# A change to a kernel

A Trainium2 kernel in raw Bass. Each change is traced through the code before it is run; then its result is given, and at the end why.

## The inputs

From the reference program:

~~~python
D_MODEL = 1024
BATCH = 1
SEQ = 1024
DEPTH = 1
HEAD_DIM = 64
Q_BLOCK = 128
CONV_WIDTH = 3
CONV_CH = 256
DSA_HEADS = 4
IDX_HEADS = 4
IDX_DIM = 64
DSA_TOPK_MAX = 256
FOX_HEADS = 4
SWA_HEADS = 4
SWA_KV_HEADS = 2
WINDOW = 128
N_BRANCH = 4
BRANCH_WIDTH = 256
D_FF = -(-8 * D_MODEL // (3 * 256)) * 256
RMS_EPS = 1e-6
N_MOD = 6
IN_SIZES = (
    CONV_CH, CONV_CH, CONV_CH,
    DSA_HEADS * HEAD_DIM, HEAD_DIM, HEAD_DIM,
    IDX_HEADS * IDX_DIM, IDX_DIM, IDX_HEADS,
    FOX_HEADS * HEAD_DIM, FOX_HEADS * HEAD_DIM, FOX_HEADS * HEAD_DIM, FOX_HEADS,
    SWA_HEADS * HEAD_DIM, SWA_KV_HEADS * HEAD_DIM, SWA_KV_HEADS * HEAD_DIM,
    N_BRANCH * D_MODEL,
)
IN_WIDTH = sum(IN_SIZES)
kernel_name = "hybrid_gated_parallel_mixers"
_drawn_inputs = setup_inputs
def setup_inputs(seed: int = 0) -> dict:
    key = jax.random.key(seed)
    ks = jax.random.split(key, 16)
    nrm = lambda k, shape, s: jax.random.normal(k, shape, jnp.float32) * s
    return {
        "x": nrm(ks[0], (BATCH, SEQ, D_MODEL), 1.0),
        "c": nrm(ks[1], (BATCH, D_MODEL), 1.0),
        "w_ada": nrm(ks[2], (DEPTH, D_MODEL, N_MOD * D_MODEL), 0.5 * D_MODEL ** -0.5),
        "b_ada": nrm(ks[3], (DEPTH, N_MOD * D_MODEL), 0.02),
        "norm_g": 1.0 + nrm(ks[4], (DEPTH, 4, D_MODEL), 0.05),
        "w_in": nrm(ks[5], (DEPTH, D_MODEL, IN_WIDTH), D_MODEL ** -0.5),
        "conv_w": nrm(ks[6], (DEPTH, CONV_WIDTH, CONV_CH), CONV_WIDTH ** -0.5),
        "fox_bias": 2.0 + nrm(ks[7], (DEPTH, FOX_HEADS), 0.5),
        "swa_sinks": nrm(ks[8], (DEPTH, SWA_HEADS), 0.5),
        "w_branch": nrm(ks[9], (DEPTH, N_BRANCH, BRANCH_WIDTH, D_MODEL), BRANCH_WIDTH ** -0.5),
        "w_o": nrm(ks[10], (DEPTH, D_MODEL, D_MODEL), D_MODEL ** -0.5),
        "w_gate": nrm(ks[11], (DEPTH, D_MODEL, D_FF), D_MODEL ** -0.5),
        "w_up": nrm(ks[12], (DEPTH, D_MODEL, D_FF), D_MODEL ** -0.5),
        "w_down": nrm(ks[13], (DEPTH, D_FF, D_MODEL), D_FF ** -0.5),
    }
def setup_inputs(seed=0):
    import zlib
    import numpy as np
    out = dict(_drawn_inputs(seed))
    spreads = {}
    factors = {'fox_bias': 2.905, 'swa_sinks': 8.0}
    for name, (base, spread) in spreads.items():
        noise = np.random.default_rng([zlib.crc32(name.encode()), seed]).standard_normal(out[name].shape)
        drawn = base * np.exp(spread * noise) if base else spread * noise
        out[name] = __import__('jax').numpy.asarray(drawn.astype(out[name].dtype))
    for name, factor in factors.items():
        out[name] = (out[name] * factor).astype(out[name].dtype)
    return out
~~~

## The kernel

This version passes the check below. Parts that the changes do not touch are left out, as marked.

~~~python
from contextlib import ExitStack, contextmanager
import concourse.bass as bass
from concourse import mybir
F32 = mybir.dt.float32
F32R = mybir.dt.float32r
BF16 = mybir.dt.bfloat16
ALU = mybir.AluOpType
ACT = mybir.ActivationFunctionType
P = 128
D = 1024
L = 1024
KT = D // P
TT = L // P
HALF = 512
HD = 64
HEADS = 4
BW = 256
BT = BW // P
# ... lines 19 to 21 left out
TOPK = min(256, L // 4)
KB0 = TOPK // P
WINDOW = 128
EPS = 1e-6
SCORE_ROUNDS, SWA_ROUNDS = 3, (5, 7)
BIG = 1e30
TAKEN = -3e38
# ... lines 29 to 36 stand in the diff
PIECES = (0, 3, 1, 5, 2, 4)
SLOTS = 6
OPERANDS, STEPS = 18, 14
STEP_BANK = (0, 1, 0, 1, 2, 3, 1)
STEP_NEW = (True, True, False, False, True, True, True)
# ... lines 42 to 48 left out
U_FOX, U_SWA, U_DSA = 0, HEADS * TT, HEADS * TT + TT
O_FOX, O_SWA, O_DSA = 0, 2 * TT, 3 * TT
MIX0 = 1
class Order:
    def __init__(self, eng, sem):
        self.eng, self.sem, self.base, self.k = eng, sem, 0, 0
# ... lines 55 to 63 left out
    def loop(self, n, per):
        start = self.base + self.k
        with self.eng.Fori(0, n) as i:
# ... lines 67 to 70 left out
def build(nc, x, w_z, w_v, w_gates, w_o, w_ffn, w_ada, cols, rows, per_head, consts, window_bias, distance, out):
    with ExitStack() as ctx:
        def sb(name, shape, dt=F32):
            return ctx.enter_context(nc.sbuf_tensor(name, shape, dt))
        def sem(name):
            return ctx.enter_context(nc.semaphore(name))
        h_t = sb("h_t", [P, 2, KT, L], F32R)
        w_t_at = nc.sbuf_base
        h_t_at = w_t_at - 2 * KT * L * 4
        w_t = sb("w_t", [P, 2, 2, GT], F32R)
        y_t_at = nc.sbuf_base
        y_t = sb("y_t", [P, 2, 2, BT, L], F32R)
        raw = sb("raw", [P, 2, GT])
        region_a_at = nc.sbuf_base
        region_a = sb("region_a", [P, 8 * L])
        region_b_at = nc.sbuf_base
        region_b = sb("region_b", [P, 8 * L])
        region_c_at = nc.sbuf_base
        region_c = sb("region_c", [P, 2 * L])
        region_d_at = nc.sbuf_base
        region_d = sb("region_d", [P, L])
# ... lines 92 to 110 left out
        stack_a = nc.alloc_sbuf_tensor_at("stack_a", [P, 4, L], F32R, offset=region_a_at)
        odd_lo = nc.alloc_sbuf_tensor_at("odd_lo", [P, L], F32R, offset=region_d_at)
        wide_a = nc.alloc_sbuf_tensor_at("wide_a", [P, 8, L], F32R, offset=region_a_at)
        wide_b = nc.alloc_sbuf_tensor_at("wide_b", [P, 4, 4, HALF], F32R, offset=region_b_at)
        slot_c = nc.alloc_sbuf_tensor_at("slot_c", [P, L], F32R, offset=region_c_at)
        h_f = nc.alloc_sbuf_tensor_at("h_f", [P, 2, KT, L], F32, offset=h_t_at)
        w_f = nc.alloc_sbuf_tensor_at("w_f", [P, 4 * GT], F32, offset=w_t_at)
        y_f = nc.alloc_sbuf_tensor_at("y_f", [P, 2, 2, BT, L], F32, offset=y_t_at)
        ya_back = nc.alloc_sbuf_tensor_at("ya_back", [P, BT, L], F32, offset=y_t_at + BT * L * 4)
        ps = ctx.enter_context(nc.psum_tensor("ps", [P, 8, HALF], F32))
        ya_dram = nc.dram_tensor("ya_dram", (P, BT, L), F32, kind="Internal").ap()
        key_dram = nc.dram_tensor("key_dram", (HD, 2, L), F32, kind="Internal").ap()
        mix_dram = nc.dram_tensor("mix_dram", (P, KT, L), F32, kind="Internal").ap()
        x1_dram = nc.dram_tensor("x1_dram", (P, TT, D), F32, kind="Internal").ap()
# ... lines 125 to 135 left out
        conv_z = region_a[:, 4 * L:4 * L + L + 2]
# ... lines 137 to 142 left out
        raw_v = region_b[:, TT * VN:TT * VN + KT * VN]
        ada_raw = [region_b[:, i * D:(i + 1) * D] for i in range(3)]
        ada_sum2 = region_b[:, TT * VN:TT * VN + 4 * D].rearrange("p (c n) -> p c n", c=4)
        x1 = region_b[:, :].rearrange("p (t n) -> p t n", t=8)
# ... lines 147 to 152 stand in the diff
        prj = region_d[:, HALF:L]
        act2 = [sig, prj]
        def y_hi(buf):
            return y_t[:, buf, 0]
        def y_lo(buf):
            return y_t[:, buf, 1]
        vw = y_t[:, :, :, :, :].rearrange("p a b c n -> p (a b c n)")
        vw_hi_flat, vw_lo_flat = vw[:, 0:KT * VN], vw[:, 4 * L:4 * L + KT * VN]
        vw_hi, vw_lo = (v.rearrange("p (k n) -> p k n", k=KT) for v in (vw_hi_flat, vw_lo_flat))
        vw_half = [slice(i * KT // 2 * VN, (i + 1) * KT // 2 * VN) for i in range(2)]
        ys = [vw[:, i * L:(i + 1) * L] for i in range(8)]
        lo_c, lo_d = [region_c[:, i * L:(i + 1) * L] for i in range(2)], region_d[:, :]
        stacks = {T_IDX: ("q", (ys[0], ys[1]), (lo_c[0], lo_c[0])),
                  T_IDX + 1: ("q", (ys[2], ys[3]), (lo_c[1], lo_c[1])),
                  T_IDX + 2: ("keys of two", (ys[4], ys[6]), (ys[5], ys[7])),
                  T_FOX: ("q", (stack_a[:, 0], stack_a[:, 1]), (lo_d, lo_d)),
# ... lines 169 to 181 stand in the diff
        slot_hi, slot_lo = [s[:, 0:HALF] for s in slot_of], [s[:, HALF:L] for s in slot_of]
        slot_f = [w_f[:, n * L + HALF:(n + 1) * L] for n in range(SLOTS - 1)] + [region_c[:, HALF:L]]
        raw_at = [raw[:, 0, 0:D], raw[:, 1, 0:D], region_d[:, :]]
        def h_block(kh, half):
# ... lines 186 to 191 left out
        t1, t1_f = b12, tuple(h_f[:, a, 0:4, HALF:L] for a in range(2))
# ... lines 193 to 204 left out
        def operand(n):
# ... lines 206 to 211 left out
            src = raw_at[b if s in (4, 5) else a]
            return src[:, HALF:L] if s in (2, 4, 6) else src[:, 0:HALF]
# ... lines 214 to 217 left out
        rows_of = [slice(0, HD), slice(HD, P)]
        def lo_halves(T):
            return 2 * sum(t < T for t in stack_order)
# ... lines 221 to 244 left out
        s_zf = sem("s_zf")
        s_z_lo = sem("s_z_lo")
        s_moved = {T: sem(f"s_moved{T}") for T in stacks }
        s_lo_odd = sem("s_lo_odd")
        s_lo_even = sem("s_lo_even")
        s_key_out = sem("s_key_out")
        s_key_in = sem("s_key_in")
# ... lines 252 to 276 left out
        s_table = sem("s_table")
        s_ys_hi = sem("s_ys_hi")
        s_ys = sem("s_ys")
        s_mix = sem("s_mix")
        s_row_sums = sem("s_row_sums")
# ... lines 282 to 287 stand in the diff
        s_oroot = sem("s_oroot")
        s_x1 = sem("s_x1")
        s_silu2 = sem("s_silu2")
# ... lines 291 to 318 left out
        fox_units = [("fox", b, 2 * pair + j) for pair in range(2) for b in reversed(range(TT)) for j in range(2)]
        swa_units = [("swa", b, None) for b in range(TT)]
        dsa_units = [("dsa", b, h) for b in reversed(range(TT)) for h in range(HEADS)]
        units = fox_units + swa_units + dsa_units
        def group_of(u):
            kind, b, h = units[u]
            if kind == "fox":
                return O_FOX + h // 2 * TT + TT - 1 - b, h % 2 == 0, h % 2 == 1
            if kind == "swa":
# ... lines 328 to 331 left out
        def group_turned(u, y):
            kind, b, h = units[u]
            src = group_bank(u)[:, BW:2 * BW].rearrange("p (c n) -> p c n", c=BT)
            q = slice(b * P, (b + 1) * P)
            if kind == "fox":
                return y[:, h // 2, q], src[:, 0]
            return y[:, :, q], src
# ... lines 339 to 343 left out
        def z_dest(T, half):
            c = slice(half * HALF, (half + 1) * HALF)
            if T < T_FOX:
                return z[:, (0, 1, 2, 3, 0, 2)[T - T_CONV], c], 1.0
            if T < T_AFS:
# ... lines 349 to 352 left out
        def stack_scale(T):
            return HD ** -0.5 if stacks[T][0] == "q" and T >= T_FOX else 1.0
        def stack_parts(T):
            _, hi, lo = stacks[T]
            return list(zip(rows_of, hi, lo))
        def score_units(n):
            every = [(b, h) for b in range(KB0, TT) for h in range(HEADS)]
            last = 2 * (T_FOX - T_CONV) - 5
# ... lines 361 to 367 stand in the diff
        afs = [("A", T_AFS), ("F", T_AFS + KT), ("S", T_AFS + 2 * KT)]
        block = ctx.enter_context(nc.Block())
        @block.sync
        def _(sp):
# ... lines 372 to 374 left out
            def ada_load(n, chunk, k):
                if n >= 3:
                    sp.wait_ge(s_ada_used, n - 2)
                src = w_ada[chunk, k] if k < KT else rows[chunk // 3:chunk // 3 + 1, :].partition_broadcast(P)
                sp.dma_start(ada_raw[n % 3], src).then_inc(s_ada[n % 3], 16)
            def tile_load(T, src, i=0, step=0):
                if T >= 2:
                    sp.wait_ge(s_w_lo, T - 1 + i * step)
                sp.dma_start(raw[:, T % 2, 0:src.shape[-1]], src).then_inc(s_raw[T % 2], 16)
# ... lines 384 to 394 left out
            for T in range(T_AFS):
                tile_load(T, w_z[T])
                if T == T_CONV + 2:
                    sp.wait_ge(s_z_lo, lo_halves(T_CONV))
                    for i, place in enumerate((stacks[T_IDX + 2][1][1], stacks[T_IDX + 2][2][1])):
                        sp.dma_start(key_dram[:, i, :], place[rows_of[1]].bitcast(F32)).then_inc(s_key_out, 16)
                if T == T_FOX:
# ... lines 402 to 404 left out
            for j in range(2):
                tile_load(T_AFS + j, w_gates[j])
            sp.wait_ge(s_logit, U_SWA)
            sp.dma_start(region_d[:, :], window_bias).then_inc(s_table, 16)
            sp.wait_ge(s_of, O_SWA)
# ... lines 410 to 427 stand in the diff
                sp.wait_ge(s, n)
                sp.dma_start(z[:, dt], mix_dram[:, dt, :]).then_inc(s_refill[dt >= 4], 16)
            for row in range(2):
                sp.dma_start(g_row[row], rows[2 + row:3 + row, :].partition_broadcast(P)).then_inc(s_rows, 16)
            for k in range(KT):
                for late in range(ADA_CUT[k], ADA_CUT[k + 1]):
                    ada_load(2 * KT + late, *ADA_LATE[late])
                T = T_GD + 2 + k
                tile_load(T, w_gates[3 * KT + T - T_GD] if T < T_WO else w_o[T - T_WO])
            for T in range(T_WO + 2, T_FFN):
                tile_load(T, w_o[T - T_WO])
# ... lines 439 to 442 left out
            for j, m in enumerate(FFN_FIRST):
# ... lines 444 to 447 left out
                tile_load(T_FFN + j, w_ffn[m])
# ... lines 449 to 469 left out
            with sp.Fori(1, FG - 1) as i:
# ... lines 471 to 481 left out
        def _(pe):
# ... lines 483 to 486 left out
            def tile_half(o, slot, half, k0=0, n=KT, m_hi=h_hi, m_lo=h_lo, read=None, between=None):
                for k in range(n):
# ... lines 489 to 492 left out
                    if read is not None:
                        mm.then_inc(read, 1)
                    if between is not None:
                        between(k)
# ... lines 497 to 538 left out
            def z_half(T, half):
# ... lines 540 to 542 left out
                if e >= 2:
                    pe.wait_ge(s_zf, e - 1)
                if T - 1 in stacks:
                    pe.wait_ge(s_z_lo, lo_halves(T - 1) + half + 1)
                tile_half(ps[:, half, :], T % 2, half).then_inc(s_z, 1)
            def z_group(T0, n):
                for T in range(T0, T0 + n):
                    z_half(T, 0)
                    z_half(T, 1)
            def wo_part(t, half, k):
                hi, lo = wo_at[k]
                tok, c = slice(t * P, (t + 1) * P), slice(half * HALF, (half + 1) * HALF)
                mm = product(ps[:, WO_BANK[t] + half, :], h_hi[:, k, tok], h_lo[:, k, tok], hi[:, c], lo[:, c],
# ... lines 556 to 572 left out
            z_group(T_IDX, T_CONV - T_IDX)
            for n in range(2 * (T_FOX - T_CONV)):
                z_half(T_CONV + n // 2, n % 2)
                for r, b, h in score_units(n):
                    if r == 0:
                        pe.wait_ge(s_z_lo, lo_halves(T_CONV))
                        for T in range(T_IDX, T_CONV):
                            pe.wait_ge(s_moved[T], 32)
# ... lines 581 to 598 left out
            def logits(u):
                kind, b, h = units[u]
# ... lines 601 to 604 left out
                if kind == "swa":
# ... lines 606 to 610 left out
                else:
                    if u == U_DSA + 2:
                        pe.wait_ge(s_moved[T_DSA + 1], 32)
                    if kind == "fox":
                        Tq, keys_of = T_FOX + h // 2, fox_keys[h // 2]
                    else:
                        Tq, keys_of = T_DSA + h // 2, dsa_keys
                    masked = kind == "fox" or b < KB0
# ... lines 619 to 623 left out
                            mm = pe.matmul(o[:, q], ident_b[:, :], tri_b[:, :], start=False, stop=True,
                                           skip_group_check=True)
                mm.then_inc(s_logit, 1)
            def turn(u):
# ... lines 628 to 633 stand in the diff
                blocks = [2 * hh + c for hh in range(HEADS) for c in ((0, 1) if b else (1,))] \
                    if kind == "swa" else range(b + 1)
                for c in blocks:
                    mm = pe.transpose(ps[:, c // 4, (c % 4) * P:(c % 4 + 1) * P],
                                      lg[u % 2][:, c * P:(c + 1) * P], ident)
                mm.then_inc(s_t, 1)
            def values(u):
                kind, b, h = units[u]
# ... lines 642 to 646 left out
                if kind == "swa":
                    cs = (0, 1) if b else (1,)
                    parts = [(hh, [(2 * hh + c, b - 1 + c, VS + hh // 2 * HD) for c in cs]) for hh in range(HEADS)]
                elif kind == "fox":
# ... lines 651 to 653 left out
                for col, terms in parts:
                    for n, (c, block_, v0) in enumerate(terms):
# ... lines 656 to 658 left out
            def turn_out(u):
                g, _, last = group_of(u)
# ... lines 661 to 663 left out
                for c in range(1 if units[u][0] == "fox" else BT):
# ... lines 665 to 667 left out
            def attention(u0, n, gate=None):
# ... lines 669 to 688 left out
                for _ in beside:
                    pass
            def gate_beside(T):
                if T is None:
                    for _ in range(5):
# ... lines 694 to 703 left out
            def gate_first(T, buf):
                for half in range(2):
                    tile_half(ps[:, 2 + half, :], T % 2, half, KT, BT, y_hi(buf), y_lo(buf)).then_inc(s_z, 1)
            z_group(T_FOX, 2)
            forget_sums(0)
            z_group(T_FOX + 2, 2)
            pe.wait_ge(s_forget, 2)
            pe.wait_ge(s_moved[T_FOX], 32)
            pe.wait_ge(s_moved[T_FOX + 2], 32)
# ... lines 713 to 716 left out
            z_group(T_SWA, 1)
            forget_sums(2)
            z_group(T_SWA + 1, 2)
            pe.wait_ge(s_forget, 4)
            pe.wait_ge(s_zf, 2 * T_AFS)
            pe.wait_ge(s_moved[T_FOX + 1], 32)
            pe.wait_ge(s_moved[T_FOX + 3], 32)
            pe.wait_ge(s_lo_odd, 64)
            pe.wait_ge(s_lo_even, 32)
            attention(U_FOX + 2 * TT, 2 * TT + TT, T_AFS)
            pe.wait_ge(s_pt, U_DSA)
            pe.wait_ge(s_of, O_DSA)
            def gate_tile(T, buf, i=0, read=None, between=None):
# ... lines 730 to 735 stand in the diff
            def gate_pairs(T0, buf, n=KT // 2):
                with pe.Fori(0, n) as i:
                    for j in range(2):
                        gate_tile(T0 + j, buf, i)
            pe.wait_ge(s_ya, 1)
            gate_first(T_AFS, 0)
            gate_tile(T_AFS + 1, 0)
# ... lines 743 to 759 stand in the diff
                                   start=True, stop=True)
                mm.then_inc(s_row_sums, 1)
            pe.wait_ge(s_ada_used, ADA_G1)
            row_sums(0)
            def column_sums(k):
                for c in range(2):
                    mm = pe.matmul(ps[:, 7, c * KT + k:c * KT + k + 1], ada_sum2[:, 1 + c, k * P:(k + 1) * P],
# ... lines 767 to 773 stand in the diff
                if k == 0:
                    pe.wait_ge(s_g_row, 1)
                    for half in range(2):
                        wo_part(2, half, k)
                    for half in range(2):
                        pe.wait_ge(s_zf, 2 * T_WO - 1 + half)
# ... lines 780 to 813 left out
            def first_half(j, half):
# ... lines 815 to 817 left out
                if j >= 2:
                    hi, lo = wide_a[:, 2 * (j - 2)], wide_a[:, 2 * (j - 2) + 1]
                else:
                    hi, lo = w_t[:, (T_FFN + j) % 2, 0], w_t[:, (T_FFN + j) % 2, 1]
                c = slice(half * HALF, (half + 1) * HALF)
                for k in range(KT):
                    w = slice(k * P, (k + 1) * P)
                    mm = product(ps[:, 2 * up + n % 2, :], hi[:, w], lo[:, w], h_hi[:, k, c], h_lo[:, k, c],
# ... lines 826 to 845 left out
            def step(i, g, s):
# ... lines 847 to 859 left out
                hi, lo, new = slot_hi[n % SLOTS], slot_lo[n % SLOTS], STEP_NEW[s]
                for k in range(KT // 2):
                    w = slice(k * P, (k + 1) * P)
                    mm = product(ps[:, 4 * g + STEP_BANK[s], :], hi[:, w], lo[:, w], m_hi[:, k], m_lo[:, k],
# ... lines 864 to 903 left out
            with pe.Fori(1, FG - 1) as i:
# ... lines 905 to 907 left out
        def _(act):
            order = Order(act, act_order)
            def split_hi(T, i=0, step=0, n=None):
                act.wait_ge(s_raw[T % 2], 16 * (T // 2 + 1) + i * (8 * step))
                if T >= 2:
                    act.wait_ge(s_z, 2 * (T - 1) + i * (2 * step))
                n = n or width(T)
                act.activation(w_t[:, T % 2, 0, 0:n], raw[:, T % 2, 0:n], ACT.Copy).then_inc(s_w_hi, 1)
            def z_half(T, half):
                if half == 0:
                    split_hi(T + 1)
                act.wait_ge(s_z, 2 * T + half + 1)
                if T in stacks:
                    c = slice(half * HALF, (half + 1) * HALF)
                    if T == T_FOX and half == 0:
                        act.wait_ge(s_conv, BT)
                    if T == T_FOX + 2 and half == 0:
                        act.wait_ge(s_key_out, 32)
                    for rows_, dst, _ in stack_parts(T):
                        ins = act.activation(dst[rows_, c], ps[rows_, half, :], ACT.Copy, scale=stack_scale(T))
                    ins.then_inc(s_zf, 1)
# ... lines 929 to 933 left out
                dst, scale = z_dest(T, half)
                act.activation(dst, ps[:, half, :], ACT.Copy, scale=scale).then_inc(s_zf, 1)
            def z_group(T0, n):
                for T in range(T0, T0 + n):
                    z_half(T, 0)
                    z_half(T, 1)
# ... lines 940 to 948 left out
            def square_sum(src, col, squares):
                order.then_wait(act.activation(squares, src, ACT.Square, accum_out=stat[:, col:col + 1]))
# ... lines 951 to 973 left out
            for t in range(1, TT + 1):
# ... lines 975 to 978 left out
                if t == 3:
                    split_hi(0)
# ... lines 981 to 987 left out
            z_group(T_IDX, T_CONV - T_IDX)
            for half in range(2 * (T_FOX - T_CONV)):
# ... lines 990 to 996 left out
            z_group(T_FOX, T_SWA - T_FOX)
            def group_hi(u):
                g, _, last = group_of(u)
# ... lines 1000 to 1006 stand in the diff
                g, first, _ = group_of(u)
                s = u % 2
                act.wait_ge(s_neg, u + 1)
                if first and g >= 4:
                    act.wait_ge(s_y_tok, g - 3)
                if kind == "swa":
# ... lines 1013 to 1017 left out
                else:
                    w = lg[s][:, 0:(b + 1) * P]
                    col = h % 2 if kind == "fox" else h
                    act.activation(w, w, ACT.Exp, bias=neg[:, s, 0:1],
                                   accum_out=den[:, g % 4, col:col + 1]).then_inc(s_exp, 1)
            def attention(u0, n):
                end = u0 + n
                exponentials(u0)
                for u in range(u0, end):
                    kind, b, h = units[u]
                    if u + 1 < end:
                        exponentials(u + 1)
# ... lines 1030 to 1035 stand in the diff
                    else:
                        dst, src = pt[u % 2][:, 0:(b + 1) * P], bank[:, 0:(b + 1) * P]
                    act.activation(dst, src, ACT.Copy).then_inc(s_pt, 1)
                    if u >= u0 + 2:
# ... lines 1040 to 1044 left out
            z_group(T_SWA, T_AFS - T_SWA)
            attention(U_FOX + 2 * TT, 2 * TT + TT)
            act.wait_ge(s_ya_in, 16 * BT)
            act.activation(y_hi(0), ya_back[:, :, :], ACT.Copy).then_inc(s_ya_hi, 1)
            def gate_tile(T, m, i=0, halves=(0, 1), bank=0):
                for half in halves:
                    act.wait_ge(s_z, i * 4 + (2 * T + half + 1))
                    act.wait_ge(s_mix, i * 4 + (MIX0 + m + half))
                    act.activation(sig, ps[:, bank + half, :], ACT.Sigmoid)
                    act.activation(prj, ps[:, 2 + half, :], ACT.Copy).then_inc(s_zf, 1)
            def gate_pairs(T0, m0, n=KT // 2):
                with act.Fori(0, n) as i:
                    for j in range(2):
                        split_hi(T0 + j + 1, i, 2, GT)
                        gate_tile(T0 + j, m0 + 2 * j, i)
            def wo_hi(k):
                T = T_WO + k
                act.wait_ge(s_raw[T % 2], 16 * (T // 2 + 1))
                if 2 <= k < 4:
                    act.wait_ge(s_z, 2 * T_WO)
                if k >= 4:
                    act.wait_ge(s_mix_lo, 2 * (k - 4) + 1)
                act.activation(wo_at[k][0], raw[:, T % 2, 0:D], ACT.Copy).then_inc(s_w_hi, 1)
            def mix_hi(dt):
                act.wait_ge(s_mix, MIX0 + 6 * KT + 2 * (dt + 1))
                act.wait_ge(s_h_read, dt + 1)
                act.activation(h_hi[:, dt], z[:, dt], ACT.Copy).then_inc(s_mix_hi, 1)
            def gate_pairs_begun(T0, m0, n=KT // 2):
                split_hi(T0 + 1, n=GT)
                gate_tile(T0, m0, bank=4)
                split_hi(T0 + 2, n=GT)
                gate_tile(T0 + 1, m0 + 2)
                gate_pairs(T0 + 2, m0 + 4, n - 1)
# ... lines 1078 to 1085 stand in the diff
            gate_tile(T_WO - 2, 8 * KT - 4)
            wo_hi(0)
            wo_hi(1)
            gate_tile(T_WO - 1, 8 * KT - 2, halves=(0,))
            for k in range(4):
                mix_hi(k)
            gate_tile(T_WO - 1, 8 * KT - 2, halves=(1,))
# ... lines 1093 to 1099 left out
            def first_split(j):
# ... lines 1101 to 1104 left out
                dst = w_t[:, T % 2, 0, 0:D] if j < 2 else wide_a[:, 2 * (j - 2)]
                act.activation(dst, raw[:, T % 2, 0:D], ACT.Copy).then_inc(s_w_hi, 1)
            first_split(0)
            first_split(1)
            def o_root(t):
                act.wait_ge(s_z, 2 * (T_WO + t + 1))
# ... lines 1111 to 1179 left out
            def a_hi(i, v):
                act.wait_ge(s_act, count(i, 4, v + 1))
                act.activation(quarter(y_hi(0), *LATE[v]), quarter(act_lo, *LATE[v]), ACT.Copy).then_inc(s_act_hi, 1)
# ... lines 1183 to 1215 left out
            def first_a_hi(n):
                act.wait_ge(s_a, n + 1)
                act.activation(y_hi(0)[:, n % 2, n // 2 * HALF:(n // 2 + 1) * HALF], act2[n % 2],
# ... lines 1219 to 1249 left out
            with act.Fori(1, FG - 1) as i:
# ... lines 1251 to 1257 left out
        def _(pool):
            order = Order(pool, pool_order)
            pool.memset(eps[:, :], EPS).then_inc(s_mix, 1)
            def split_lo(T, i=0, step=0, n=None):
                n = n or width(T)
                pool.wait_ge(s_w_hi, T + 1 + i * step)
                pool.tensor_tensor(w_t[:, T % 2, 1, 0:n], raw[:, T % 2, 0:n],
                                   w_t[:, T % 2, 0, 0:n].bitcast(F32), ALU.subtract).then_inc(s_w_lo, 1)
# ... lines 1266 to 1275 left out
            for t in range(TT):
                h_lo_part(2 * t)
                h_lo_part(2 * t + 1)
                if t == 2:
                    split_lo(0)
            def stack_moves(T):
                kind, hi, lo = stacks[T]
                if kind == "k":
                    pool.wait_ge(s_zf, 2 * T + 2)
                    moves = [(hi[i], hi[i], i) for i in range(2)]
                else:
                    pool.wait_ge(s_z_lo, lo_halves(T) + 2)
                    moves = [(hi[0], lo[0], 0), (hi[1], lo[1], 1)] if kind == "q" else [(p, p, 0) for p in (hi[0], lo[0])]
                for dst, src, i in moves:
                    pool.dma_start(dst[rows_of[1 - i]], src[rows_of[i]]).then_inc(s_moved[T], 16)
            def lo_moves(pair):
                T = T_FOX + 2 + pair
                lo = stacks[T][2][0]
                pool.wait_ge(s_z_lo, lo_halves(T) + 2)
                if pair == 0:
                    pool.wait_ge(s_moved[T_FOX + 1], 32)
                else:
                    pool.wait_ge(s_logit, 2 * TT)
                for half_rows in rows_of:
                    pool.dma_start(odd_lo[half_rows], lo[rows_of[1]]).then_inc(s_lo_odd, 16)
                pool.wait_ge(s_lo_odd, 32 * (pair + 1))
                pool.dma_start(lo[rows_of[1]], lo[rows_of[0]]).then_inc(s_lo_even, 16)
            for T in range(1, T_AFS + 1):
                split_lo(T)
                if T - 1 in s_moved:
                    stack_moves(T - 1)
                if T - 1 in (T_FOX + 2, T_FOX + 3):
                    lo_moves(T - 1 - T_FOX - 2)
            def gate_tile(T, dt, first, i=0):
                for half in range(2):
                    c = slice(half * HALF, (half + 1) * HALF)
                    pool.wait_ge(s_zf, i * 4 + (2 * T + half + 1))
                    mix = z[:, i * 2 + dt, c]
                    if first:
                        pool.tensor_tensor(mix, sig, prj, ALU.mult).then_inc(s_mix, 1)
                    else:
                        order.then_wait(pool.tensor_tensor(sig, sig, prj, ALU.mult))
                        pool.tensor_tensor(mix, mix, sig, ALU.add).then_inc(s_mix, 1)
            def gate_pairs(T0, first, n=KT // 2):
                with order.loop(n, 0 if first else 4) as i:
                    for j in range(2):
                        split_lo(T0 + j + 1, i, 2, GT)
                        gate_tile(T0 + j, j, first, i)
            def wo_lo(k):
                T = T_WO + k
                hi, lo = wo_at[k]
# ... lines 1327 to 1329 left out
                pool.tensor_tensor(lo, raw[:, T % 2, 0:D], hi.bitcast(F32), ALU.subtract).then_inc(s_w_lo, 1)
            pool.wait_ge(s_ya_hi, 1)
            pool.tensor_tensor(y_lo(0), ya_back[:, :, :], y_hi(0).bitcast(F32), ALU.subtract).then_inc(s_ya, 1)
            gate_pairs(T_AFS, True)
            pool.wait_ge(s_ys_hi, 1)
            pool.tensor_tensor(y_lo(0), y_s, y_hi(0).bitcast(F32), ALU.subtract).then_inc(s_ys, 1)
# ... lines 1336 to 1352 stand in the diff
                    pool.wait_ge(s_refill[0], 48)
                gate_tile(T_GD + j, j, False)
            pool.wait_ge(s_refill[1], 64)
            with order.loop(KT // 2 - 2, 4) as i:
                for j in range(2):
                    split_lo(T_GD + 2 + j + 1, i, 2, GT)
                    gate_tile(T_GD + 2 + j, 2 + j, False, i)
            split_lo(T_WO - 1, n=GT)
            gate_tile(T_WO - 2, KT - 2, False)
            wo_lo(0)
            wo_lo(1)
            gate_tile(T_WO - 1, KT - 1, False)
            for k in range(2, KT):
                wo_lo(k)
            def first_split_lo(j):
                T = T_FFN + j
                pool.wait_ge(s_w_hi, T + 1)
                if j < 2:
                    hi, lo = w_t[:, T % 2, 0, 0:D], w_t[:, T % 2, 1, 0:D]
                else:
                    hi, lo = wide_a[:, 2 * (j - 2)], wide_a[:, 2 * (j - 2) + 1]
                pool.tensor_tensor(lo, raw[:, T % 2, 0:D], hi.bitcast(F32), ALU.subtract).then_inc(s_w_lo, 1)
# ... lines 1375 to 1396 left out
            def combine(i, g, k, ahead=0):
                a, b = (raw_at[p] for p in PAIR[g])
                low, high = slice(0, HALF), slice(HALF, L)
# ... lines 1400 to 1439 left out
            def first_a_lo(n):
                c = slice(n // 2 * HALF, (n // 2 + 1) * HALF)
                pool.wait_ge(s_a_hi, n + 1)
                pool.tensor_tensor(y_lo(0)[:, n % 2, c], act2[n % 2], y_hi(0)[:, n % 2, c].bitcast(F32),
# ... lines 1444 to 1453 left out
            with pool.Fori(1, FG - 1) as i:
# ... lines 1455 to 1462 left out
        def _(dve):
# ... lines 1464 to 1467 left out
            def ada(n, k, dst):
                dve.wait_ge(s_ada[n % 3], 16 * (n // 3 + 1))
                src, s = ada_raw[n % 3], silu_c[:, k:k + 1] if k < KT else 1.0 / P
                if k == 0:
                    ins = dve.tensor_scalar(dst, src, s, None, ALU.mult)
                else:
                    dve.wait_ge(s_ada_used, n - (2 if 2 * KT <= n < ADA_G1 else 0))
                    ins = dve.scalar_tensor_tensor(dst, src, s, dst, ALU.mult, ALU.add)
# ... lines 1476 to 1526 left out
            dve.wait_ge(s_fln, 1)
            order.then_wait(dve.scalar_tensor_tensor(lf[:, 2, :], lf[:, 0, :], 0.0, lf[:, 1, :], ALU.min,
                                                     ALU.subtract))
# ... lines 1530 to 1537 stand in the diff
                ins.then_inc(s_z_lo, 1)
            def stack_lo(T):
                for half in range(2):
                    stack_lo_half(T, half)
            for T in range(T_IDX, T_CONV):
                stack_lo(T)
            def top_k(blocks, n):
# ... lines 1545 to 1547 left out
                with dve.Fori(0, n):
                    for i, b in enumerate(blocks):
                        dve.max(top8[:, i, :], sc_at[b])
                    dve.drain()
                    for i, b in enumerate(blocks):
# ... lines 1553 to 1574 left out
            for c in range(BT):
                dve.wait_ge(s_zf, 2 * (T_CONV + 2 * c + 2))
                dve.tensor_tensor(conv_z[:, 2:L + 2], z[:, 2 * c], z[:, 2 * c + 1], ALU.mult).then_inc(s_prod, 1)
                dve.wait_ge(s_prod, c + 1)
                order.wait()
                order.then_wait(dve.tensor_scalar(pt[c], conv_z[:, 0:L], conv_w[:, c, 0:1], None, ALU.mult))
                for k in (1, 2):
                    order.then_wait(dve.scalar_tensor_tensor(pt[c], conv_z[:, k:L + k], conv_w[:, c, k:k + 1],
                                                             pt[c], ALU.mult, ALU.add))
            for c in range(BT):
                dve.wait_ge(s_zf, 2 * (T_CONV + 5 + c))
# ... lines 1586 to 1592 left out
            def forget_sums(h0):
                for j in range(2):
                    dve.wait_ge(s_fp, h0 + j + 1)
                    for b in range(TT):
                        src = ps[:, 4 + 2 * j + b // 4, (b % 4) * P:(b % 4 + 1) * P]
                        dst = forget[:, j, b * P:(b + 1) * P]
                        if b == 0:
                            ins = dve.tensor_copy(dst, src)
                        else:
                            ins = dve.tensor_scalar(dst, src, forget[:, j, b * P - 1:b * P], None, ALU.add)
                        if b < TT - 1:
                            order.then_wait(ins)
                    ins.then_inc(s_forget, 1)
                dve.wait_ge(s_forget, h0 + 2)
            def dsa_bias(u):
# ... lines 1608 to 1614 stand in the diff
                    order.mark(dve.scalar_tensor_tensor(spare[:, 0:n], dist, slope, sc_at[b], ALU.mult, ALU.add))
            def group_norm(u):
                kind, b, h = units[u]
                g, _, last = group_of(u)
                if not last:
                    return
                nh = 2 if kind == "fox" else HEADS
                dve.wait_ge(s_pv, u + 1)
                d, r = den[:, g % 4, 0:nh], rec[:, g % 2, 0:nh]
                if kind == "swa":
# ... lines 1625 to 1631 left out
            def group_lo(u):
                kind, b, h = units[u]
                g, _, last = group_of(u)
                if not last:
                    return
                if kind == "swa":
                    dve.wait_ge(s_turned, g + 1)
                    dst, src = group_turned(u, y_s)
# ... lines 1640 to 1647 stand in the diff
                s, w = u % 2, (b + 1) * P
                o = logits_ps(u)
                dve.wait_ge(s_logit, u + 1)
                if u >= 2:
                    dve.wait_ge(s_t, u - 1)
                if kind == "swa":
                    if u == U_SWA:
                        dve.wait_ge(s_table, 16)
                    for hh in range(HEADS):
                        ins = dve.tensor_tensor_reduce(
                            window_cols(lg[s], b)[:, hh], window_cols(o, b)[:, hh],
                            window_cols(region_d[:, :], b)[:, hh], 1.0, TAKEN, ALU.add, ALU.max,
# ... lines 1660 to 1666 left out
                if kind == "dsa":
                    order.wait()
                bias = spare[:, 0:w] if kind == "dsa" else forget[:, h % 2, 0:w]
# ... lines 1670 to 1673 left out
            def attention(u0, n):
                end = u0 + n
                dsa = units[u0][0] == "dsa"
# ... lines 1677 to 1694 left out
            for T in range(T_FOX, T_SWA):
                stack_lo(T)
                if T == T_FOX + 1:
# ... lines 1698 to 1704 left out
            attention(U_FOX + 2 * TT, 2 * TT + TT)
            top_k(range(KB0, TT), rounds - rounds_done[KB0])
            top_k(range(KB0 + 1, TT), rounds - rounds_done[TT - 1])
# ... lines 1708 to 1718 stand in the diff
            dve.wait_ge(s_rows, 32)
            def g_rows(j):
                dve.wait_ge(s_row_sums, j + 1)
                sums = ps[:, 4 + 2 * j:6 + 2 * j, :].rearrange("p a n -> p (a n)")
# ... lines 1723 to 1775 left out
            def t_rest(T):
# ... lines 1777 to 1779 left out
                hi, lo = t_of[T]
                dve.tensor_tensor(lo, t_f_of[T][1], hi.bitcast(F32), ALU.subtract).then_inc(s_t_lo[T], 1)
# ... lines 1782 to 1815 left out
            def sums(i, g, s):
# ... lines 1817 to 1822 left out
                def add(dst, src, bank):
                    dve.tensor_tensor(dst, ps[:, 4 * g + bank, :], src, ALU.add).then_inc(s_u, 1)
# ... lines 1825 to 1841 left out
            def product(i, v):
# ... lines 1843 to 1845 left out
                if v == 0:
                    dve.wait_ge(s_step, count(i, STEPS, 10))
                    src = ps[:, 4, :]
                else:
                    dve.wait_ge(s_u, count(i, 12, 6 + {1: 3, 2: 4, 3: 6}[v]))
                    src = at
                dve.tensor_tensor(at, src, quarter(act_hi, f, half), ALU.mult).then_inc(s_act, 1)
            def a_rest(i, v):
                dve.wait_ge(s_act_hi, count(i, 4, v + 1))
                dve.tensor_tensor(quarter(y_lo(0), *LATE[v]), quarter(act_lo, *LATE[v]),
                                  quarter(y_hi(0), *LATE[v]).bitcast(F32), ALU.subtract).then_inc(s_act_lo, 1)
            def ffn_group(i, last):
# ... lines 1858 to 1872 left out
                for q in range(2 * TT):
                    c, t = down_order(q, last)
                    so_far = z[:, t, c * HALF:(c + 1) * HALF]
                    src = ps[:, q % (8 if last else 4), :]
                    dve.wait_ge(s_y, i * 16 + (q + 1))
                    dve.tensor_tensor(src if last else so_far, src, so_far, ALU.add).then_inc(s_yf, 1)
                    if last and c and t >= 1:
                        y_norm(t - 1)
            with dve.Fori(1, FG - 1) as i:
# ... lines 1882 to 1888 left out
def _host():
# ... lines 1890 to 1895 left out
    dist = i - j + P
    window = np.stack([np.where((dist >= 0) & (dist < WINDOW), -(2.0 ** -(h + 1)) * dist, -BIG)
                       for h in range(HEADS)], 1).astype(f).reshape(P, HEADS * 2 * P)
    distance = -(i + (L - P) - np.arange(L)[None, :]).astype(f)
    return consts, window, distance
def kernel(x, c, w_ada, b_ada, norm_g, w_in, conv_w, fox_bias, swa_sinks, w_branch, w_o, w_gate, w_up, w_down):
# ... lines 1902 to 1930 left out
    w_gates = np.stack(gates)
# ... lines 1932 to 1947 left out
    consts, window, distance = _host()
    feeds = {"x": x[0], "w_z": w_z, "w_v": w_v, "w_gates": w_gates, "w_o": w_ot, "w_ffn": w_ffn, "w_ada": w_adat,
             "cols": cols, "rows": rows, "per_head": per_head, "consts": consts, "window_bias": window,
             "distance": distance}
    nc = bacc.Bacc("TRN2", target_bir_lowering=False, num_devices=1)
    arrays, args = {}, {}
    for name, a in feeds.items():
        a = np.ascontiguousarray(a)
        arrays[f"in_{name}"] = a
        args[name] = nc.dram_tensor(f"in_{name}", a.shape, mybir.dt.from_np(a.dtype), kind="ExternalInput").ap()
    args["out"] = nc.dram_tensor("out", (L, D), F32, kind="ExternalOutput").ap()
    build(nc, **args)
    r = run_bass_kernel_spmd(nc, [arrays], core_ids=[0])
    return r.results[0]["out"].reshape(1, L, D)
~~~

## The check

Each version is built for the chip and then run in the instruction-level simulator with its race detector on. The run must end, and the outputs must be finite and agree with the reference within bounds. A version can fail by a data race, a semaphore race, a deadlock, NaN or inf, wrong values, a read of memory that it has not written, or a refusal by the build. The simulator fills memory that was never written with NaN and refuses most reads of bytes that still belong to an earlier tile. The race detector takes semaphore waits and drains, with what follows from them, as order. Queue order serves between TensorE's matmuls and transposes, except in the row-tile case below; on another engine it does not order a compute instruction's write after an earlier compute instruction's read, whatever the distance. It also counts as data races, when nothing orders them, two engines on one PSUM bank and 32-partition quadrant, reads included; two matmuls from different row tiles of one tiling mode into one bank and quadrant; and two Pool instructions in which different Q7 cores both read or both write the same 16 partitions, the cores being counted from each operand's start partition. A wait on an engine's compute instruction covers its earlier compute instructions. Most reads of SBUF or PSUM bytes last written under another tensor's name are refused, padding included.

## Change 1, to the kernel above

~~~diff
--- before.py
+++ after.py
@@ -29,8 +29,9 @@
 VD, VF, VS, VWI, VFF = 0, 64, 320, 448, 452
 VN = 456
 T_IDX, T_CONV, T_FOX, T_SWA, T_AFS = 0, 3, 9, 13, 16
-T_DSA = T_AFS + 3 * KT
-T_GD = T_DSA + 2
+T_DSA = T_AFS + 3 * KT - 1
+T_LAST = T_DSA + 2
+T_GD = T_LAST + 1
 T_WO = T_GD + KT
 T_FFN = T_WO + KT
 GT = (KT + BT) * P
@@ -147,6 +148,7 @@
         ada_sum1 = region_c[:, :].rearrange("p (c n) -> p c n", c=2)
         forget = ada_sum1
         y_s = region_c[:, :].rearrange("p (c n) -> p c n", c=BT)
+        far = region_c[:, L:2 * L]
         g_row = [region_c[:, 0:L], region_c[:, L:2 * L]]
         h_tmp = region_d[:, :]
         sig = region_d[:, 0:HALF]
@@ -169,13 +171,13 @@
                   T_FOX + 1: ("q", (stack_a[:, 3], ys[0]), (lo_d, lo_d)),
                   T_FOX + 2: ("k", (ys[5], ys[7]), (stack_a[:, 2], stack_a[:, 2])),
                   T_FOX + 3: ("k", (ys[1], ys[2]), (ys[3], ys[3])),
-                  T_DSA: ("q", (ys[0], ys[1]), (lo_c[0], lo_c[0])),
-                  T_DSA + 1: ("q", (ys[2], ys[3]), (lo_c[1], lo_c[1]))}
+                  T_DSA: ("q", (ys[4], ys[5]), (lo_c[0], lo_c[0])),
+                  T_DSA + 1: ("q", (ys[6], ys[7]), (lo_c[0], lo_c[0]))}
         idx_keys = (ys[4], ys[4]), (ys[5], ys[5])
         dsa_keys = (stack_a[:, 1], stack_a[:, 1]), (stack_a[:, 2], stack_a[:, 2])
         fox_keys = [(stacks[T_FOX + 2 + i][1], (stacks[T_FOX + 2 + i][2][0], odd_lo[:, :])) for i in range(2)]
         stack_order = sorted(stacks)
-        wo_at = [(ys[2 * k], ys[2 * k + 1]) for k in range(4)] + [(wide_a[:, 2 * k], wide_a[:, 2 * k + 1]) for k in range(4)]
+        wo_at = [(ys[k], ys[k + 1]) for k in (4, 6, 0, 2)] + [(wide_a[:, 2 * k], wide_a[:, 2 * k + 1]) for k in range(4)]
         waste = w_t[:, :, :, D:GT]
         w_flat = w_t[:, :, :, :].rearrange("p a b n -> p (a b n)")
         slot_of = [w_flat[:, n * L:(n + 1) * L] for n in range(SLOTS - 1)] + [slot_c[:, :]]
@@ -282,6 +284,7 @@
         s_g_row = sem("s_g_row")
         s_h_read = sem("s_h_read")
         s_spill = sem("s_spill")
+        s_spill_last = sem("s_spill_last")
         s_refill = [sem("s_refill_first"), sem("s_refill_rest")]
         s_mix_hi = sem("s_mix_hi")
         s_mix_lo = sem("s_mix_lo")
@@ -361,7 +364,7 @@
             upto = [len(every) * max(m, 0) // last for m in range(last + 1)] + [len(every)] * 5
             return [(i, *every[i]) for i in range(upto[n - 1] if n else 0, upto[n])]
         def gate_tiles(T):
-            return T_AFS <= T < T_DSA or T_GD <= T < T_WO
+            return T_AFS <= T < T_DSA or T_LAST <= T < T_WO
         def width(T):
             return GT if gate_tiles(T) else D
         branch_buf = {"A": 0, "F": 1, "S": 0, "D": 1}
@@ -410,18 +413,25 @@
             sp.wait_ge(s_ya_out, 16 * BT)
             for ch in range(BT):
                 sp.dma_start(ya_back[:, ch], ya_dram[:, ch, :]).then_inc(s_ya_in, 16)
-            with sp.Fori(0, 3 * KT // 2 - 1) as i:
+            with sp.Fori(0, 3 * KT // 2 - 2) as i:
                 for j in range(2):
                     tile_load(T_AFS + 2 + j, w_gates[i * 2 + (2 + j)], i, 2)
+            tile_load(T_DSA - 1, w_gates[3 * KT - 2])
             tile_load(T_DSA, w_z[T_AFS])
             tile_load(T_DSA + 1, w_z[T_AFS + 1])
-            for dt in range(1, KT):
+            sp.wait_ge(s_ys, 1)
+            sp.dma_start(far, distance).then_inc(s_table, 16)
+            tile_load(T_LAST, w_gates[3 * KT - 1])
+            def spill(dt, s):
                 sp.wait_ge(s_mix, MIX0 + 2 * (2 * KT + dt + 1))
-                sp.dma_start(mix_dram[:, dt, :], z[:, dt]).then_inc(s_spill, 16)
-            sp.dma_start(region_d[:, :], distance).then_inc(s_table, 16)
-            for j in range(2):
-                tile_load(T_GD + j, w_gates[3 * KT + j])
-            sp.wait_ge(s_spill, 16 * (KT - 1))
+                sp.dma_start(mix_dram[:, dt, :], z[:, dt]).then_inc(s, 16)
+            for dt in range(1, KT - 1):
+                spill(dt, s_spill)
+            tile_load(T_GD, w_gates[3 * KT])
+            spill(KT - 1, s_spill_last)
+            tile_load(T_GD + 1, w_gates[3 * KT + 1])
+            sp.wait_ge(s_spill, 16 * (KT - 2))
+            sp.wait_ge(s_spill_last, 16)
             after = U_DSA + HEADS * TT
             for dt, (s, n) in enumerate(((s_logit, after), (s_logit, after), (s_lg, after), (s_t, after - 1), (s_t, after),
                                          (s_pv, after - 1), (s_pv, after)), 1):
@@ -628,6 +638,8 @@
                 kind, b, h = units[u]
                 if u in (U_FOX, U_DSA):
                     pe.wait_ge(s_z_lo, lo_halves(T_SWA if u == U_FOX else T_GD))
+                    if u == U_DSA:
+                        pe.wait_ge(s_zf, 2 * T_GD)
                 pe.wait_ge(s_exp, u + 1)
                 if u >= 1:
                     pe.wait_ge(s_pt, u)
@@ -730,6 +742,8 @@
                 pe.wait_ge(s_w_lo, i * 2 + (T + 1))
                 for half in range(2):
                     pe.wait_ge(s_zf, i * 4 + (2 * T + half - 1))
+                    if T == T_LAST:
+                        pe.wait_ge(s_z_lo, lo_halves(T_DSA + 1) + half + 1)
                     tile_half(ps[:, half, :], T % 2, half, read=read if half else None,
                               between=None if half else between)
                     tile_half(ps[:, 2 + half, :], T % 2, half, KT, BT, y_hi(buf), y_lo(buf)).then_inc(s_z, 1)
@@ -743,17 +757,19 @@
             gate_pairs(T_AFS + 2, 0, KT // 2 - 1)
             gate_pairs(T_AFS + KT, 1)
             pe.wait_ge(s_ys, 1)
-            gate_pairs(T_AFS + 2 * KT, 0)
-            z_group(T_DSA, T_GD - T_DSA)
+            gate_pairs(T_AFS + 2 * KT, 0, KT // 2 - 1)
+            gate_tile(T_DSA - 1, 0)
+            z_group(T_DSA, 2)
+            gate_tile(T_LAST, 0)
             pe.wait_ge(s_moved[T_DSA], 32)
             pe.wait_ge(s_key_in, 64)
             attention(U_DSA, HEADS * TT, T_GD)
             pe.wait_ge(s_pt, U_DSA + HEADS * TT)
             pe.wait_ge(s_of, O_DSA + TT)
-            gate_first(T_GD, 1)
-            gate_tile(T_GD + 1, 1)
-            gate_pairs(T_GD + 2, 1, KT // 2 - 2)
-            gate_tile(T_WO - 2, 1)
+            gate_first(T_GD, 0)
+            gate_tile(T_GD + 1, 0)
+            gate_pairs(T_GD + 2, 0, KT // 2 - 2)
+            gate_tile(T_WO - 2, 0)
             def row_sums(j):
                 for c in range(2):
                     mm = pe.matmul(ps[:, 4 + 2 * j + c, :], ones, ada_sum2[:, 3 * j, c * HALF:(c + 1) * HALF],
@@ -767,7 +783,7 @@
                                    ones[:, 0:1], start=True, stop=True)
                 if k == KT - 1:
                     mm.then_inc(s_mod, 1)
-            gate_tile(T_WO - 1, 1, read=s_h_read, between=column_sums)
+            gate_tile(T_WO - 1, 0, read=s_h_read, between=column_sums)
             for k in range(KT):
                 pe.wait_ge(s_w_lo, T_WO + k + 1)
                 pe.wait_ge(s_mix_lo, k + 1)
@@ -1000,7 +1016,7 @@
                 if not last or units[u][0] == "swa":
                     return
                 act.wait_ge(s_turned, g + 1)
-                dst, src = group_turned(u, y_hi(1))
+                dst, src = group_turned(u, y_hi(1 if units[u][0] == "fox" else 0))
                 act.activation(dst, src, ACT.Copy).then_inc(s_o_hi, 1)
             def exponentials(u):
                 kind, b, h = units[u]
@@ -1030,6 +1046,8 @@
                     act.wait_ge(s_t, u + 1)
                     if u >= u0 + 2:
                         act.wait_ge(s_pv, u - 1)
+                    if u == U_DSA + 1:
+                        act.wait_ge(s_spill_last, 16)
                     bank = ps[:, 0:2, :].rearrange("p a n -> p (a n)")
                     if kind == "swa":
                         dst, src = window_cols(pt[u % 2], b), window_cols(bank, b)
@@ -1078,8 +1096,12 @@
             gate_pairs_begun(T_AFS, 0)
             act.activation(y_hi(0), y_s, ACT.Copy).then_inc(s_ys_hi, 1)
             gate_pairs(T_AFS + KT, 2 * KT)
-            gate_pairs(T_AFS + 2 * KT, 4 * KT)
-            z_group(T_DSA, T_GD - T_DSA)
+            gate_pairs(T_AFS + 2 * KT, 4 * KT, KT // 2 - 1)
+            split_hi(T_DSA)
+            gate_tile(T_DSA - 1, 6 * KT - 4)
+            z_group(T_DSA, 2)
+            split_hi(T_GD)
+            gate_tile(T_LAST, 6 * KT - 2)
             attention(U_DSA, HEADS * TT)
             gate_pairs_begun(T_GD, 6 * KT, KT // 2 - 1)
             split_hi(T_WO - 1, n=GT)
@@ -1336,17 +1358,20 @@
             pool.wait_ge(s_mix, MIX0 + 2 * KT)
             gate_pairs(T_AFS + KT, False)
             pool.wait_ge(s_mix, MIX0 + 4 * KT)
-            gate_pairs(T_AFS + 2 * KT, False)
-            for T in range(T_DSA + 1, T_GD + 1):
-                split_lo(T)
-                if T == T_DSA + 1:
-                    pool.wait_ge(s_key_out, 32)
-                    pool.wait_ge(s_spill, 16 * (KT - 1))
-                    for i, dst in enumerate((dsa_keys[0][0], dsa_keys[1][0])):
-                        for half_rows in rows_of:
-                            pool.dma_start(dst[half_rows], key_dram[:, i, :]).then_inc(s_key_in, 16)
-                if T - 1 in s_moved:
-                    stack_moves(T - 1)
+            gate_pairs(T_AFS + 2 * KT, False, KT // 2 - 1)
+            split_lo(T_DSA)
+            gate_tile(T_DSA - 1, KT - 2, False)
+            split_lo(T_DSA + 1)
+            stack_moves(T_DSA)
+            split_lo(T_LAST)
+            pool.wait_ge(s_key_out, 32)
+            pool.wait_ge(s_spill, 16 * (KT - 2))
+            for i, dst in enumerate((dsa_keys[0][0], dsa_keys[1][0])):
+                for half_rows in rows_of:
+                    pool.dma_start(dst[half_rows], key_dram[:, i, :]).then_inc(s_key_in, 16)
+            stack_moves(T_DSA + 1)
+            split_lo(T_GD)
+            gate_tile(T_LAST, KT - 1, False)
             for j in range(2):
                 split_lo(T_GD + j + 1, n=GT)
                 if j == 1:
@@ -1530,8 +1555,8 @@
             def stack_lo_half(T, half):
                 c = slice(half * HALF, (half + 1) * HALF)
                 dve.wait_ge(s_zf, 2 * T + half + 1)
-                if T == T_FOX + 1 and half == 0:
-                    dve.wait_ge(s_moved[T_FOX], 32)
+                if T in (T_FOX + 1, T_DSA + 1) and half == 0:
+                    dve.wait_ge(s_moved[T - 1], 32)
                 for rows_, hi, lo in stack_parts(T):
                     ins = dve.scalar_tensor_tensor(lo[rows_, c], ps[rows_, half, :], stack_scale(T),
                                                    hi[rows_, c].bitcast(F32), ALU.mult, ALU.subtract)
@@ -1608,7 +1633,7 @@
                 _, b, h = units[u]
                 n = (b + 1) * P
                 slope = 2.0 ** -(HEADS + 1 + h)
-                dist = region_d[:, L - n:L]
+                dist = far[:, L - n:L]
                 if b < KB0:
                     order.mark(dve.tensor_scalar(spare[:, 0:n], dist, slope, None, ALU.mult))
                 else:
@@ -1640,8 +1665,8 @@
                     dve.tensor_copy(dst, src).then_inc(s_of, 1)
                 else:
                     dve.wait_ge(s_o_hi, (g if kind == "fox" else g - TT) + 1)
-                    dst, src = group_turned(u, y_lo(1))
-                    hi, _ = group_turned(u, y_hi(1))
+                    dst, src = group_turned(u, y_lo(1 if kind == "fox" else 0))
+                    hi, _ = group_turned(u, y_hi(1 if kind == "fox" else 0))
                     dve.tensor_tensor(dst, src, hi.bitcast(F32), ALU.subtract).then_inc(s_of, 1)
             def biased(u):
                 kind, b, h = units[u]
@@ -1708,11 +1733,11 @@
             assert all(n == rounds for n in rounds_done.values())
             for b in range(KB0, TT):
                 order.mark(dve.tensor_scalar(sc_at[b], sc_at[b], TAKEN / 2, -BIG, ALU.is_gt, ALU.mult))
-            for T in range(T_DSA, T_GD):
+            for T in range(T_DSA, T_LAST):
                 stack_lo(T)
             order.wait()
             dve.wait_ge(s_table, 32)
-            dve.wait_ge(s_spill, 16 * (KT - 1))
+            dve.wait_ge(s_spill, 16 * (KT - 2))
             attention(U_DSA, HEADS * TT)
             for late, (chunk, k) in enumerate(ADA_LATE):
                 ada(2 * KT + late, k, ada_sum2[:, chunk - 2])
~~~

### Trace

1. Hunks in order.
 - Constants: T_DSA=39, T_LAST=41, T_GD=42; T_WO=50 and T_FFN=58 stay.
 - `far` names region_c columns L:2L.
 - DSA query stacks move to ys[4..7] and both use lo_c[0]; `wo_at` is permuted.
 - New semaphore `s_spill_last`.
 - `gate_tiles` counts T_LAST.
 - sp: loop of 10, single loads of 38 to 43, distance into `far`, spill split 6+1.
 - PE `turn`: wait s_zf 2*T_GD at U_DSA. `gate_tile`: wait s_z_lo at T_LAST. PE sequence: S is 3 pairs, tile 38, z 39 and 40, gate 41; D uses buffer 0.
 - ACT: DSA outputs to y_hi(0), a wait at U_DSA+1, the reordered gate sequence.
 - Pool: reordered splits, key loads and moves.
 - DVE: wait before stack T_DSA+1, `far` as bias source, y_lo(0), spill count 96.

2. Tile numbering. The sp loop loads T=18..37 with gates 2..21, then 38 takes 22, 39 and 40 take w_z[16] and [17], 41 takes 23, 42 takes 24, 43 takes 25. The gate loop after that begins at T_GD+2=44 with `w_gates[3 * KT + T - T_GD]`=26. All 32 gates appear once. `width`: 38 is GT, 39 and 40 are D, 41 and 42 are GT, which matches the sources.

3. ACT splits. `gate_pairs(T_AFS + 2 * KT, 4 * KT, 3)` treats 32..37 and splits 33..38. Then `split_hi(T_DSA)` splits 39; z_half(39,0) splits 40; z_half(40,0) splits 41; `split_hi(T_GD)` splits 42. `gate_pairs_begun(T_GD...)` goes on at 43. Pool: the loop splits 33..38, then 39, 40, 41, 42; the next loop starts at T_GD+1=43. s_w_hi and s_w_lo therefore stay T+1.

4. s_mix. Tile 38 is the 23rd gate: ACT waits 1+44 and 1+45, which 22 earlier tiles plus one half give. T_LAST waits 47 and 48. Tile 42 waits 49 and 50. Spill dt=6 waits 1+2*23=47, dt=7 waits 49. Pool writes z6 for tile 38 and z7 for tile 41, so the counts name the right rows.

5. Does the new order deadlock? Load 41 first waits s_ys 1, met before the S tiles, and s_w_lo 40 (split of 39). Pool split_lo(40) needs split_hi(40), which needs s_z 78, tile 38. Pool stack_moves(39) needs s_z_lo 16, from DVE after s_zf 80. PE tile 40 needs those lows; DVE on stack 40 needs s_moved[39], already issued. Pool split_lo(41) needs ACT in z_half(40,0) and load 41. Then Pool waits s_spill 96: sp issues these after load 41 and needs only s_mix 47. stack_moves(40) needs PE tile 40, independent of tile 41. split_lo(42) needs load 42, behind the six spills, and s_z 82. PE tile 41 needs s_w_lo 42 and s_z_lo 18. Then Pool makes s_mix 49, spill 7 goes out, and sp goes on. Every wait points backwards.

6. Can gate tile 41 overwrite PSUM that ACT or DVE still reads? Half 0 waits s_zf 81 (ACT finished bank 0 of tile 40) and s_z_lo 17 (DVE finished it); half 1 waits 82 and 18. Banks 2 and 3 were last read for tile 38, s_zf 78. No two engines meet there.

7. The attention follows tile 41 directly. Could it reach banks 0 to 3 while ACT still reads tile 41? `turn` writes banks 0 and 1, and at U_DSA it waits s_zf 84, the second half of tile 41. `values` comes later on PE and needs the turned weights, so its bank is behind the same wait. Logits may run before it. The definition of `logits_ps` is left out; the printed `forget_sums` reads its sums from banks 4 to 7, and PE waits `s_forget` before attention, and `gate_first` writes banks 2 and 3 after `s_of`. That fits logits in 4 to 7 and group sums in 2 and 3, but the exact banks are not shown.

8. `far`. It overlays y_s chunk 1. ACT reads y_s for y_hi(0), Pool waits s_ys_hi, reads y_s and raises s_ys; sp waits s_ys 1 before the DMA. DVE's earlier y_s writes precede these reads. Later users: lo_c[1] no longer appears in the DSA stacks, and g_row[1] is loaded after sp waits s_lg `after`, which follows every bias built from `far` on DVE. DVE waits s_table 32 before reading. The first wait for 16 cannot be met by the second DMA, because s_ys lies beyond the SWA units. region_d is now free for sig and prj during tile 41, which is why the table had to leave it.

9. Both DSA stacks share lo_c[0]. The moves for 39 read its rows to ys[4] and ys[5]; DVE waits `s_moved[T - 1]` at 32 before the first half of stack 40 writes it. The Trainium skill says only the full DMA count means the data landed; two DMAs make 32, so the wait is complete. PE needs nothing from lo_c[0], as a "q" stack holds both parts in its hi places. Stack 40 is awaited at U_DSA+2, whose head is 2, the first to use T_DSA+1.

10. ys[4..7] are y buffer 1 (hi and lo). F tiles 24..31 read them; ACT writes stack 39 after having waited s_z far beyond 64. Tile 41 reads buffer 0, which stays intact. DSA outputs go to y_hi(0) and y_lo(0): ACT passed s_z 84 in gate_tile(T_LAST) before attention, and DVE's lows wait s_o_hi. D tiles read buffer 0 after s_of O_DSA+TT. PE, both engines and all D calls agree on buffer 0.

11. `wo_at`. k=0 and 1 now write ys[4..7], free once the DSA logits are over; ACT reaches them after attention. k=2 and 3 write ys[0..3], the D operand, behind `act.wait_ge(s_z, 2 * T_WO)`. Later `first_a_hi` overwrites ys[0..1], but its input depends on products issued after the output projection. Some later y_f users are left out and cannot be judged.

12. Spill split. The refill waits imply z1 and z2 keys, z3 spare, z4 and z5 lg, z6 and z7 pt. Keys are loaded by Pool after s_spill 96; DVE waits 96 before z3..z5; pt[0] at u=40 follows through s_t. Only z7 is late. U_DSA=40, so pt[1] is first written at u=41, exactly where ACT waits `s_spill_last` 16. sp waits both semaphores before reading mix_dram back. 96 is six DMAs in full, so no partial count can meet it.

13. New operands: names stay region_c and y_t for write and read, and the start partitions are as in the earlier stacks. The Pool Order loop is counted with 3 trips of 4, and two separate tiles follow in the form used for T_WO-2. No instruction becomes illegal.

14. Weighing: no fault was found. The riskiest access is the attention's use of PSUM just after tile 41, closed for banks 0 to 3 by `pe.wait_ge(s_zf, 2 * T_GD)`; next is pt[1] over z7, closed by `act.wait_ge(s_spill_last, 16)`. What remains open is the unseen logits bank, where a data race would show. The forecast is a pass.

Verdict before the run: it passes the check (chance of passing: 81 in 100).

### Result

The version passed the check. It also gave the right result on a Trainium2 chip.

## Why change 1 passed

A near version deadlocked:

~~~text
DeadlockException: Deadlock detected!
simulate(): machine quiescent with 16 timeline(s) still parked — deadlock:
  core 0 I-202: parked on SemWait { wait: SyncWait { sync_type: semaphore, id: 179, ant_name: Some("s_mix"), wait_mode: sem_ge_imm, wait_value: Some(49), wait_reg: None }, receive_overhead_ns: 0 }
  core 0 I-3361: parked on SemWait { wait: SyncWait { sync_type: semaphore, id: 136, ant_name: Some("s_zf"), wait_mode: sem_ge_imm, wait_value: Some(84), wait_reg: None }, receive_overhead_ns: 12 }
[cut]
~~~

From that version to this one:

~~~diff
--- before.py
+++ after.py
@@ -423,9 +423,12 @@
             sp.dma_start(far, distance).then_inc(s_table, 16)
             tile_load(T_LAST, w_gates[3 * KT - 1])
-            for dt in range(1, KT):
+            def spill(dt, s):
                 sp.wait_ge(s_mix, MIX0 + 2 * (2 * KT + dt + 1))
-                sp.dma_start(mix_dram[:, dt, :], z[:, dt]).then_inc(s_spill if dt < KT - 1 else s_spill_last, 16)
-            for j in range(2):
-                tile_load(T_GD + j, w_gates[3 * KT + j])
+                sp.dma_start(mix_dram[:, dt, :], z[:, dt]).then_inc(s, 16)
+            for dt in range(1, KT - 1):
+                spill(dt, s_spill)
+            tile_load(T_GD, w_gates[3 * KT])
+            spill(KT - 1, s_spill_last)
+            tile_load(T_GD + 1, w_gates[3 * KT + 1])
             sp.wait_ge(s_spill, 16 * (KT - 2))
             sp.wait_ge(s_spill_last, 16)
~~~

The change could most easily have broken at the sync queue's order around the last gate tile. `spill(KT - 1, s_spill_last)` waits for s_mix 1 + 2*(16+7+1) = 49, the count Pool reaches only with the second half of `gate_tile(T_LAST, KT - 1, False)`. Pool runs `split_lo(T_GD)` before that, which needs ACT's `split_hi(T_GD)`, also placed before ACT's own `gate_tile(T_LAST, ...)`, and that needs the raw tile 42.

The line that keeps it right is `tile_load(T_GD, w_gates[3 * KT])`, placed after the six earlier spills (the last needs 47) and before the seventh. Load 42 itself needs only s_w_lo 41.

The near version issued both T_GD loads after all seven spills. Sync then waits for 49, Pool for ACT's split, ACT for load 42, and load 42 stands behind sync's wait. The message shows the two ends: a wait for s_mix 49, likely that spill, and one for s_zf 84, likely `pe.wait_ge(s_zf, 2 * T_GD)` in `turn`, since ACT never processes tile 41. The rest of the list is cut.

The deciding rule comes from the code: a wait holds back everything later in its engine's stream, so nothing the awaited increment needs may be issued after it. The chip run, separately from the simulator, gave the right result.

The trace in hindsight. The forecast was right. Step 5 decided it: "split_lo(42) needs load 42, behind the six spills" and then "Pool makes s_mix 49, spill 7 goes out" is the order the near version lacked. Step 4 supplies the counts 47 and 49, which recount correctly.

Step 14 did not rank the sync order among the riskiest places, though that is where the near version failed.

Step 7 rested on left-out lines for the logits and group-sum banks, and step 12 inferred from the refill waits which rows of z the attention overlays. Step 11 left later users of the y buffers open. The pass settles the logits-bank doubt for the checker, whose detector counts bank conflicts.

To carry over. When a change puts spills that wait on a tile's result and loads of later tiles on one queue, check whether another engine needs one of those loads before it can produce that result; if so, the load must be issued before the wait.
